# A change to a kernel

A Trainium2 kernel in raw Bass. Each change is traced through the code before it is run; then its result is given, and at the end why.

## The inputs

From the reference program:

~~~python
D_MODEL = 1024
BATCH = 1
SEQ = 256
DEPTH = 2
MOBA_HEAD_DIM = 128
MOBA_HEADS = D_MODEL // (2 * MOBA_HEAD_DIM)
MOBA_BLOCK = 256
MOBA_TOPK = 3
MOBA_QBLOCK = 32
GLA_DV = 128
GLA_HEADS = D_MODEL // (2 * GLA_DV)
GLA_DK = GLA_DV // 2
GLA_GATE_RANK = 16
GLA_GATE_NORM = 16.0
GLA_CHUNK = 64
GDN_DK = 128
GDN_DV = 128
GDN_HEADS = D_MODEL // GDN_DV
GDN_CONV = 4
GDN_CHUNK = 64
RPE_BUCKETS = 32
RPE_MAX_DIST = 2048
N_EXPERTS = 64
TOP_K = 6
N_GROUPS = 8
TOPK_GROUPS = 4
D_EXPERT = 256
D_SHARED = 256
ROUTED_SCALE = 2.5
MOE_BLOCK = 128
DEEPNORM_ALPHA = float((2 * DEPTH) ** 0.25)
DEEPNORM_BETA = float((8 * DEPTH) ** -0.25)
LN_EPS = 1e-5
NORM_EPS = 1e-6
N_EVEN = (DEPTH + 1) // 2
N_ODD = DEPTH // 2
MOBA_W = MOBA_HEADS * MOBA_HEAD_DIM
GLA_QK_W = GLA_HEADS * GLA_DK
GLA_V_W = GLA_HEADS * GLA_DV
EVEN_SPLITS = (MOBA_W, MOBA_W, MOBA_W, GLA_QK_W, GLA_QK_W, GLA_V_W, GLA_V_W, GLA_GATE_RANK)
EVEN_IN = sum(EVEN_SPLITS)
EVEN_MIX = MOBA_W + GLA_V_W
GRID_W = 64
def setup_inputs(seed=0):
    out = dict(first_inputs(seed))
    for name, value in second_inputs(seed + 1).items():
        if name != "x":
            out[name + "_2"] = value
    return out
def setup_inputs(seed=0):
    import zlib
    import numpy as np
    out = dict(_drawn_inputs(seed))
    spreads = {}
    factors = {'rpe_bias': 4.466,
     'ev_gk_w2': 4.68,
     'ev_gk_b': 8.0,
     'ev_norm': 8.0,
     'od_a_log': 3.877,
     'od_dt_bias': 3.18,
     'od_norm': 21.715,
     'ctx_2': 5.701,
     'b_mod_2': 5.454,
     'pool_scale_2': 5.573,
     'q_norm_g_2': 8.0,
     'k_norm_g_2': 8.0,
     'hy_conv_b_2': 8.0,
     'hy_b1_2': 8.0,
     'hy_b2_2': 5.433,
     'hy_freq_2': 8.0}
    for name, (base, spread) in spreads.items():
        noise = np.random.default_rng([zlib.crc32(name.encode()), seed]).standard_normal(out[name].shape)
        drawn = base * np.exp(spread * noise) if base else spread * noise
        out[name] = jnp.asarray(drawn.astype(out[name].dtype))
    for name, factor in factors.items():
        out[name] = (out[name] * factor).astype(out[name].dtype)
    return out
~~~

## The kernel

This version passes the check below. Parts that the changes do not touch are left out, as marked.

~~~python
import math
from contextlib import ExitStack
import numpy as np
import concourse.bass as bass
from concourse import mybir
F32 = mybir.dt.float32
ACT = mybir.ActivationFunctionType
ALU = mybir.AluOpType
AX = mybir.AxisListType
D = 1024
T = 256
NE = 64
# ... lines 13 to 88 left out
    first = ("ident", "flip", "ones", "eps", "incl", "after", "same", "before", "iota", "level", "hot", "rset")
# ... lines 90 to 96 left out
    return np.concatenate([blk[n] for n in order], 1).astype(np.float32), at, lo
# ... lines 98 to 113 left out
    def up(self, kind, *key):
        name = STAGE.get(kind.split("_")[0], kind)
        s = self.ev.sem(f"{name}_{self.name}")
        self.n[name] = self.n.get(name, 0) + 1
        self.now = (s, self.n[name])
        self.ev.table[kind, key] = self.now
        return s, 1
    def also(self, kind, *key):
        self.ev.table[kind, key] = self.now
    def arrive(self, s, *key):
        self.n[s] = self.n.get(s, 0) + 16
        self.ev.table["landed", key] = (self.ev.sem(s), self.n[s])
        return self.ev.sem(s), 16
# ... lines 127 to 138 left out
        self.ids, self.i, self.freed = list(range(8)), 0, {}
# ... lines 140 to 142 left out
        before = self.freed.get(b, ())
# ... lines 144 to 146 left out
class Slots:
# ... lines 148 to 151 left out
        self.ids, self.i, self.held = list(range(NS)), 0, {}
    def take(self, key):
        s = self.ids[self.i % len(self.ids)]
        self.i += 1
        before = self.held.get(s)
# ... lines 157 to 163 stand in the diff
        def sb(name, shape, dt=F32):
            return ctx.enter_context(nc.sbuf_tensor(name, shape, dt))
# ... lines 166 to 170 left out
        ev = Events(sem)
# ... lines 172 to 188 stand in the diff
        rtS = sb("rtS", [128, 2, 66])
        rtG = sb("rtG", [128, 2, 12])
# ... lines 191 to 195 left out
        wP = sb("wP", [128, 16, 128])
# ... lines 197 to 202 left out
        def F(name, *dims):
            c0, n = tab_at[name]
            v = tab[:, c0:c0 + n]
            return v.rearrange("p (a b) -> p a b", b=dims[-1]) if dims else v
        cond, modb, vec = F("cond", 3, 8), F("modb", 18, 8), F("vec", 11, 8)
# ... lines 208 to 214 stand in the diff
        def S(i, *dims):
            v = slab[:, i, :]
            if len(dims) == 1:
                return v[:, 0:dims[0]]
            if len(dims) == 2:
                return v[:, 0:dims[0] * dims[1]].rearrange("p (a b) -> p a b", b=dims[1])
            return v[:, 0:dims[0] * dims[1] * dims[2]].rearrange("p (a b c) -> p a b c", b=dims[1], c=dims[2])
# ... lines 222 to 225 left out
        def flat(v):
            return v.rearrange("p a b -> p (a b)")
        def pair(v):
            return v.rearrange("p (m n) -> p m n", m=2)
        def mm(e, o, lhsT, rhs, start, stop, skip=False):
            return e.matmul(o, lhsT, rhs, start=start, stop=stop, skip_group_check=skip)
# ... lines 232 to 234 left out
        def afn(e, o, i, fn, scale=1.0, bias=0.0, acc=None):
            return e.activation(o, i, fn, bias=bias, scale=scale, accum_out=acc)
        def ts(e, o, a, s1, s2, op0, op1=None):
            if s2 is None:
                return e.tensor_scalar(o, a, s1, None, op0)
            return e.tensor_scalar(o, a, s1, s2, op0, op1)
        def bank(*key):
            return ps[banks.of.get(key, 0)]
        def fill_bank(e, key, *freed_by):
            b, before = banks.take(key, *freed_by)
            for x in before:
# ... lines 246 to 252 stand in the diff
            s, before = slots.take(key)
            if before is not None:
                e.wait_ge(*on("used", before))
            return s
        def load(e, key, src):
            s = next_slot(e, key)
            e.dma_start(place(s)[:, 0:src.shape[1]], src).then_inc(*Q.arrive(f"w{s}", key))
# ... lines 260 to 301 left out
        def out_pe(e, kind, src, ready, res, between=None):
            take_y(e, ("y_res", res))
            for q in range(4):
                if ready[q] is not None:
                    e.wait_ge(*on(*ready[q]))
# ... lines 307 to 363 stand in the diff
# ... lines 364 to 367 left out
# ... lines 368 to 395 stand in the diff
            for j in range(8):
                i = ts(e, hT[:, j, :], xT[:, j, :], mc(0, 1, j), mc(0, 0, j), ALU.mult, ALU.add)
            i.then_inc(*V.up("e_h"))
            e.wait_ge(*V.now)
            ts(e, xT[:, :, :], xT[:, :, :], ALPHA, None, ALU.mult).then_inc(*V.up("x_scaled"))
# ... lines 401 to 420 left out
        def heads_act(e, kind, x, n, sq, rn, scale, ready, rn_free=None):
# ... lines 422 to 509 left out
# ... lines 510 to 523 stand in the diff
            e.dma_start(scr.ap(), rs_t[0:4, 0, :]).then_inc(*G.arrive("tab", "tab"))
            e.wait_ge(*on("landed", "tab"))
            for qt in range(2):
                src = bass.AP(scr, 128 * (1 - qt), [[1, 128], [512, 4], [1, 256]])
                e.dma_start(hank[:, qt, :, :], src).then_inc(*G.arrive("tab", "hank"))
        def even_pe(e):
            p = fill_bank(e, ("e_tab",), ("e_tabc",))
            e.wait_ge(*on("landed", "in"))
            mm(e, p[0:4, :], rpe33, K("hot")[0:33, :], True, True).then_inc(*P.up("e_tab"))
# ... lines 533 to 540 stand in the diff
# ... lines 541 to 544 left out
# ... lines 545 to 550 stand in the diff
# ... lines 551 to 563 left out
# ... lines 564 to 571 stand in the diff
# ... lines 572 to 574 left out
            for m in range(2):
                p = fill_bank(e, ("g_a", m), ("g_am", m))
                for h in (0, 2, 1, 3):
# ... lines 578 to 580 left out
                    t = mm(e, p[:, h * 128:h * 128 + 128], gke[po:po + 64, j, m * 128:m * 128 + 128],
# ... lines 582 to 591 stand in the diff
# ... lines 592 to 604 left out
                if c:
                    e.wait_ge(*on("g_st", c - 1))
                    for h in (0, 2, 1, 3):
# ... lines 608 to 612 left out
# ... lines 613 to 621 stand in the diff
                e.wait_ge(*on("e_proj", i))
                afn(e, dst, bank("e_proj", i)[:, :], ACT.Copy, scale=scale).then_inc(*C.up("e_ev", i))
            proj(0, flat(e_qk[:, 0:2, :]), 128 ** -0.5)
# ... lines 625 to 632 stand in the diff
                    acc=stat[:, 1, q:q + 1]).then_inc(*C.up("e_ex", q))
            for h in range(4):
                e.wait_ge(*on("e_pv", h))
                afn(e, e_mix[:, h, :], bank("e_pv", h)[:, 0:256], ACT.Copy).then_inc(*C.up("e_mx", h))
# ... lines 637 to 646 left out
# ... lines 647 to 664 stand in the diff
            def proj(i, dst, rows=128, cols=512, tokens=False):
# ... lines 666 to 684 stand in the diff
                                negate=True).then_inc(*V.up("e_max", q))
                e.wait_ge(*on("e_ex", q))
# ... lines 687 to 692 stand in the diff
# ... lines 693 to 697 left out
            ts(e, gz, gz, 0.0, None, ALU.min).then_inc(*V.up("dve"))
# ... lines 699 to 701 left out
            ts(e, gz, gz, 1.0 / 16, None, ALU.mult).then_inc(*V.up("dve"))
            e.wait_ge(*V.now)
            e.tensor_tensor_scan(flat(gb), K("rset"), flat(gz), 0.0, ALU.mult, ALU.add).then_inc(*V.up("dve"))
            e.wait_ge(*V.now)
# ... lines 706 to 713 stand in the diff
            e.tensor_tensor(gkn, e_gqk[:, 2:4, :], ge2, ALU.mult).then_inc(*V.up("g_k"))
            e.wait_ge(*on("g_tr"))
            e.tensor_copy(flat(gknt), bank("g_tr")[:, :]).then_inc(*V.up("g_kt"))
            for m in range(2):
# ... lines 718 to 727 stand in the diff
                    e.wait_ge(*on("g_o", c))
                    e.wait_ge(*on("g_st", c - 1))
                for j in range(2):
# ... lines 731 to 733 left out
                    else:
                        t = e.scalar_tensor_tensor(g_st[:, j, :], g_st[:, j, :], g_dl[:, j * 4 + c:j * 4 + c + 1], u,
# ... lines 736 to 743 stand in the diff
                t = afn(e, gate[:, i:i + 2, :], gate[:, i:i + 2, :], ACT.Silu)
# ... lines 745 to 882 left out
        def moe_sp(e, l, before):
            load(e, ("m_rt", l), A["router"][l])
# ... lines 885 to 892 stand in the diff
                    for x in (2 * q, 2 * q + 1):
                        key = ("m_w", l, x, part)
                        s = next_slot(e, key)
                        if q < 2 and s >= NS:
                            for b in before:
                                e.wait_ge(*on(*b))
                        src = A["moe_d"][l, x] if part == "d" else A["moe_gu"][l, x, part // 4]
                        e.dma_start(place(s), src).then_inc(*Q.arrive(f"w{s}", key))
            slots.ids, slots.i = list(range(NS)), 0
            over(e, l, over_sp, Q)
# ... lines 903 to 1140 left out
        d_tm, d_tt, d_pm = S(1, 16, 128), S(2, 16, 128), wP
        d_kc, d_st, d_vn = S(7, 16, 128), S(1, 8, 128), S(4, 8, 128)
# ... lines 1143 to 1149 stand in the diff
            return v.rearrange("p (a b) -> p a b", a=4)
        def delta_sp(e):
# ... lines 1152 to 1166 stand in the diff
                mm(e, p[:, m * 8:m * 8 + 8], K("incl"), d_g[:, m, :], True, True)
                mm(e, p[:, 16 + m * 8:24 + m * 8], K("same"), d_g[:, m, :], True, True)
            for c in (0, 2, 1, 3):
# ... lines 1170 to 1172 left out
                t = mm(e, p[:, 32 + c * 8:40 + c * 8], ones[po:po + 64, :], d_g[po:po + 64, c // 2, :], True, True)
# ... lines 1174 to 1184 stand in the diff
                for j, g, h, m in tiles(i):
# ... lines 1186 to 1188 left out
                e.wait_ge(*on("d_cv", 8 + i))
# ... lines 1190 to 1205 stand in the diff
                for j, g, h, m in tiles(i):
# ... lines 1207 to 1210 left out
            for i in range(4):
                p = fill_bank(e, ("d_gr", i), ("d_ge", i))
                for j, g, h, m in tiles(i):
# ... lines 1214 to 1221 stand in the diff
                    e.wait_ge(*(on("d_tt", lv - 1, i) if lv else on("d_at", i)))
# ... lines 1223 to 1225 left out
                for i in range(4):
# ... lines 1227 to 1229 left out
                    for j, g, h, m in tiles(i):
                        x = d_tt[:, g, :] if lv else ident
                        mm(e, p[:, j * 128:j * 128 + 128], x, d_pm[:, g, :], True, True)
# ... lines 1233 to 1249 stand in the diff
# ... lines 1250 to 1256 left out
            for c in range(4):
                m, off = c // 2, (c % 2) * 64
                if c:
                    for i in range(2):
                        p = bank("d_va", c, i)
                        e.wait_ge(*on("d_st", c - 1, i))
                        for j in range(4):
                            h = 4 * i + j
# ... lines 1265 to 1291 left out
        def delta_act(e):
# ... lines 1293 to 1313 left out
            for i in range(4):
                e.wait_ge(*on("d_proj", 12 + i))
                afn(e, d_gate[:, 2 * i:2 * i + 2, :], pair(bank("d_proj", 12 + i)[:, :]), ACT.Copy).then_inc(
# ... lines 1317 to 1320 left out
# ... lines 1321 to 1358 stand in the diff
                    ACT.Copy).then_inc(*C.up("d_oT", c))
            gate_act(e, "d_n", d_oT, d_gate, 8, ("d_oT", 3))
        def delta_dve(e):
# ... lines 1362 to 1380 left out
            ts(e, d_tz, d_qq, 2.0, None, ALU.mult)
            chain(ts(e, d_g, d_g, 0.0, None, ALU.max))
# ... lines 1383 to 1388 stand in the diff
                e.wait_ge(*on("d_raw", n))
                for k in range(4):
# ... lines 1391 to 1397 left out
# ... lines 1398 to 1403 stand in the diff
            for i in range(4):
                e.wait_ge(*on("h_rn", "d_q", i))
# ... lines 1406 to 1417 stand in the diff
# ... lines 1418 to 1421 left out
# ... lines 1422 to 1437 stand in the diff
# ... lines 1438 to 1441 left out
# ... lines 1442 to 1452 stand in the diff
# ... lines 1453 to 1455 left out
                for i in range(4):
                    e.wait_ge(*on("d_u", lv, i))
                    for kind, b, x in (("d_tm", "d_u", d_tm), ("d_tt", "d_u2", d_tt)):
                        o = x[:, 4 * i:4 * i + 4, :]
# ... lines 1460 to 1467 stand in the diff
# ... lines 1468 to 1471 left out
                if c < 3:
                    if c:
                        e.wait_ge(*on("d_sq", c))
                    for i in range(2):
                        e.wait_ge(*on("d_up", c, i))
                        for j in range(4):
# ... lines 1478 to 1481 left out
                            else:
                                t = e.scalar_tensor_tensor(d_st[:, h, :], d_st[:, h, :],
# ... lines 1484 to 1492 stand in the diff
            g1, rs = comb[:, 2 + w, :], rs_t[:, w, 0:256]
# ... lines 1494 to 1506 left out
        a_q, a_k, a_v = S(0, 8, 256), S(1, 8, 256), S(2, 4, 256)
        a_av, a_ag, a_bg = S(2, 8, 256)[:, 4:6, :], S(2, 8, 256)[:, 6:8, :], S(3, 8, 256)
# ... lines 1509 to 1523 left out
        def attn_pe(e):
            rstd_pe(e, "ax", S(7, 8, 256))
            rstd_pe(e, "ac", S(6, 8, 256))
            e.wait_ge(*on("n_h", "ax"))
# ... lines 1528 to 1533 stand in the diff
                e.wait_ge(*on("n_h", "ac"))
                for o, src in ((0, a_hc), (1, hT)):
                    p = fill_bank(e, key + (o,), (key[0] + "c", o))
                    for m in range(2):
                        for k in range(8):
                            a1, a2 = (u[:, k, m * 128:m * 128 + 128], src[:, k, :]) if key[0] == "a_k" else \
                                (src[:, k, m * 128:m * 128 + 128], u[:, k, :])
# ... lines 1541 to 1546 stand in the diff
            for i, (x, j, ready) in enumerate(A_ROT):
                p = fill_bank(e, ("a_rot", i), ("a_roped", i))
                e.wait_ge(*on(*ready))
# ... lines 1550 to 1601 left out
        def attn_act(e):
# ... lines 1603 to 1630 left out
            afn(e, a_bg[:, 0:6, :], a_bg[:, 0:6, :], ACT.Silu).then_inc(*C.up("a_gate"))
# ... lines 1632 to 1636 left out
                sin_act(e, i)
# ... lines 1638 to 1647 stand in the diff
                    o = x[:, 2 * i:2 * i + 2, :]
# ... lines 1649 to 1729 left out
# ... lines 1730 to 1736 stand in the diff
# ... lines 1737 to 1739 left out
# ... lines 1740 to 1746 stand in the diff
        y_PQ, y_yt = S(1, 8, 256)[:, 0:4, :], S(1, 8, 256)[:, 4:6, :]
        DC, DS, CT, ST, FC, FS = (pair(K(n)) for n in ("dc", "ds", "dct", "dst", "fc", "fs"))
        Y_FILT = [(m, dr, o, hf) for m in range(2) for dr in range(2) for o in range(2) for hf in range(2)]
# ... lines 1750 to 1949 left out
        def hyena_dve(e):
# ... lines 1951 to 2023 left out
            for i in range(4):
                o = u[:, 2 * i:2 * i + 2, :]
                e.tensor_tensor(o, xT[:, 2 * i:2 * i + 2, :], bc(rs_t[:, 0, 0:256], 2), ALU.mult).then_inc(
# ... lines 2027 to 2031 left out
# ... lines 2032 to 2045 stand in the diff
# ... lines 2046 to 2092 left out
            program(Unwritten())
# ... lines 2094 to 2100 stand in the diff
            sp_program(e)
        @block.gpsimd
        def _(e):
            pool_program(e)
        @block.scalar
        def _(e):
            act_program(e)
        @block.vector
        def _(e):
            dve_program(e)
        @block.tensor
        def _(e):
# ... lines 2113 to 2119 stand in the diff
        f = np.zeros((128, a.shape[1]), np.float32)
        f[0:a.shape[0]] = a
        fields[name] = f
# ... lines 2123 to 2144 left out
    put("hw1", v["hy_w1_2"][0])
# ... lines 2146 to 2152 stand in the diff
        n += a.shape[1]
    return np.concatenate(list(fields.values()), 1), at
def packed(v):
    out = {}
    def columns(w, a, b):
# ... lines 2158 to 2169 stand in the diff
# ... lines 2170 to 2204 left out
~~~

## The check

Each version is built for the chip and then run in the instruction-level simulator with its race detector on. The run must end, and the outputs must be finite and agree with the reference within bounds. A version can fail by a data race, a semaphore race, a deadlock, NaN or inf, wrong values, a read of memory that it has not written, or a refusal by the build. The simulator fills memory that was never written with NaN and refuses most reads of bytes that still belong to an earlier tile.

## Change 1, to the kernel above

~~~diff
--- before.py
+++ after.py
@@ -157,7 +157,7 @@
         self.held[s] = key
         self.of[key] = s
         return s, before
-NS = 6
+NS = 4
 def build(nc, A, out, at, lo, tab_at):
     ctx = ExitStack()
     with ctx:
@@ -172,17 +172,17 @@
         P, C, V, G, Q = (Ticks(ev, n) for n in ("pe", "act", "dve", "pool", "sp"))
         on = ev.at
         banks, slots = Banks(), Slots()
-        wbuf = sb("wbuf", [128, NS, 2048])
+        wbuf = sb("wbuf", [128, 6, 2048])
         cst = sb("cst", [128, A["consts"].shape[1]])
         tab = sb("tab", [128, A["table"].shape[1]])
         xT = sb("xT", [128, 8, T])
         hT = sb("hT", [128, 8, T])
         slab = sb("slab", [128, 9, 2048])
-        cz = sb("cz", [128, 2, 8, 32])
+        cs = sb("cs", [128, 3, 8])
         misc = sb("misc", [128, 2048])
         mods = sb("mods", [128, 18, 8])
         modc = sb("modc", [128, 2, 8])
-        kc_x = sb("kc_x", [128, 2, 512])
+        acc = sb("acc", [128, 2, 1024])
         rs_t = sb("rs_t", [128, 2, 512])
         comb = sb("comb", [128, 4, 8])
         warm = sb("warm", [1, 1])
@@ -208,7 +208,7 @@
         conv_w, colv, hyf = F("conv"), F("cols"), F("hyf")
         rpe33, gkw2, poolw = F("rpe")[0:33, :], F("gkw2")[0:16, :], F("poolw", 2, 64)
         hw1, hw2, rtb, adt = F("hw1")[0:33, :], F("hw2")[0:64, :], F("rtb", 2, 64), F("adt", 2, 8)
-        pick = F("pick")
+        one_f = F("one")
         ident, flip, ones = K("ident"), K("flip"), K("ones")
         eps5, eps6 = K("eps")[:, 0:1], K("eps")[:, 1:2]
         one_c = K("eps")[:, 2:3]
@@ -246,7 +246,7 @@
                 e.wait_ge(*on(*x))
             return ps[b]
         def place(s):
-            return wbuf[:, s, :] if s < NS else (S(7, 2048), S(8, 2048), flat(wP[:, :, :]))[s - NS]
+            return wbuf[:, s, :] if s < 6 else (S(7, 2048), S(8, 2048), flat(wP[:, :, :]))[s - 6]
         def unit(key, a, b):
             return place(slots.of.get(key, 0))[:, 0:a * b].rearrange("p (a b) -> p a b", b=b)
         def next_slot(e, key):
@@ -307,57 +307,54 @@
                 down(e, (kind, q), [src[:, 2 * q, :], src[:, 2 * q + 1, :]], q == 0, q == 3)
                 if q == 1 and between is not None:
                     between()
-        TASKS = [(s_, hf, 6 * l, False) for l in range(2) for s_ in range(6) for hf in range(2)]
-        TASKS += [(s_, hf, 12 + 3 * l, l == 0 and s_ < 2) for l in range(2) for s_ in range(3) for hf in range(2)]
-        def ada_sp(e, n):
-            for q in range(2):
-                load(e, ("ada", n, q), A["ada"][n, q])
-        def ada_first(e, n):
-            base = TASKS[n][2]
-            p = fill_bank(e, ("ada_row", n), ("ada_cp", n))
-            if n == 0:
-                e.wait_ge(*on("ca"))
-            for q in range(2):
-                e.wait_ge(*on("landed", ("ada", n, q)))
-                u = unit(("ada", n, q), 4, 512)
-                for i in range(4):
-                    t = mm(e, p[32 * i:32 * i + 32, :], cz[:, 0 if base < 12 else 1, 4 * q + i, :], u[:, i, :], q == 0,
-                           q == 1, True)
-                t.then_inc(*P.up("ada_row", n, q))
-                P.also("used", ("ada", n, q))
-        def ada_second(e, n):
-            half = TASKS[n][1]
+        TASKS = [(r, 0, False) for r in range(12)] + [(12, 1, False), (13, 1, False), (14, 1, False), (12, 2, True),
+                                                      (13, 2, True), (15, 1, False), (16, 1, False), (17, 1, False)]
+        E_ADA, D_ADA, A_ADA = range(2, 8), range(8, 17), range(17, 20)
+        def ada_at(n, q):
+            return flat(unit(("ada", n, q), 1, 2048)) if n < 2 else wbuf[:, 4 + q % 2, :]
+        def ada_steps(e, tasks):
+            for n in tasks:
+                c, total = TASKS[n][1], acc[:, n % 2, :]
+                for k in range(8):
+                    q, i = k // 2, k % 2
+                    w = ada_at(n, q)[:, i * 1024:i * 1024 + 1024]
+                    if i == 0:
+                        e.wait_ge(*on("landed", ("ada", n, q)))
+                    if k == 0:
+                        if n > 1:
+                            e.wait_ge(*on("ada_col", n - 2))
+                        t = ts(e, total, w, cs[:, c, 0:1], None, ALU.mult)
+                    else:
+                        e.wait_ge(*on("ada_sum", n, k - 1))
+                        t = e.scalar_tensor_tensor(total, w, cs[:, c, k:k + 1], total, ALU.mult, ALU.add)
+                    t.then_inc(*V.up("ada_sum", n, k))
+                    V.also("used", ("ada", n, q))
+                    yield k
+        def some(steps, n):
+            for _ in range(n):
+                next(steps)
+        def ada_pool(e, tasks, *ready):
+            for x in ready:
+                e.wait_ge(*on(*x))
+            for n in tasks:
+                for q in range(4):
+                    if n > tasks[0] or q > 1:
+                        e.wait_ge(*on("used", ("ada", n - (q < 2), (q + 2) % 4)))
+                    e.dma_start(wbuf[:, 4 + q % 2, :], A["ada"][TASKS[n][0], q]).then_inc(
+                        *G.arrive(f"ada_w{q % 2}", ("ada", n, q)))
+        def ada_pe(e, n):
             p = fill_bank(e, ("ada_col", n), ("mods", n))
-            l0 = 64 * half
-            e.wait_ge(*on("ada_cp", n))
+            e.wait_ge(*on("ada_sum", n, 7))
             for k in range(8):
-                t = mm(e, p[l0:l0 + 64, 2 * k:2 * k + 2], kc_x[:, n % 2, k * 64:k * 64 + 64], pick, True, True, True)
+                t = mm(e, p[:, k:k + 1], acc[:, n % 2, k * 128:k * 128 + 128], one_f, True, True, True)
             t.then_inc(*P.up("ada_col", n))
-        ada_open = [None]
-        def ada_pe(e, n):
-            ada_first(e, n)
-            if ada_open[0] is not None:
-                ada_second(e, ada_open[0])
-            ada_open[0] = n
-        def ada_pe_end(e):
-            ada_second(e, ada_open[0])
-            ada_open[0] = None
-        def ada_act(e, n):
-            e.wait_ge(*on("ada_row", n, 1))
-            if n > 1:
-                e.wait_ge(*on("ada_col", n - 2))
-            afn(e, kc_x[:, n % 2, :], bank("ada_row", n)[:, :], ACT.Copy).then_inc(*C.up("ada_cp", n))
         def ada_dve(e, n):
-            s, half, base, ctx_too = TASKS[n]
-            l0 = 64 * half
-            pv = bank("ada_col", n)[l0:l0 + 64, 0:16].rearrange("p (j v) -> p j v", v=2)
-            one = 1.0 if s in (1, 4) and (base < 12 or s == 1) else 0.0
+            r, _, of_ctx = TASKS[n]
+            one = 1.0 if r in (1, 4, 7, 10, 13, 16) else 0.0
+            dst = modc[:, r - 12, :] if of_ctx else mods[:, r, :]
             e.wait_ge(*on("ada_col", n))
-            if ctx_too:
-                e.scalar_tensor_tensor(modc[l0:l0 + 64, s, :], pv[:, :, 1], one, modb[l0:l0 + 64, base + s, :],
-                                       ALU.add, ALU.add)
-            e.scalar_tensor_tensor(mods[l0:l0 + 64, base + s, :], pv[:, :, 0], one, modb[l0:l0 + 64, base + s, :],
-                                   ALU.add, ALU.add).then_inc(*V.up("mods", n))
+            e.scalar_tensor_tensor(dst, bank("ada_col", n)[:, 0:8], one, modb[:, r, :], ALU.add, ALU.add).then_inc(
+                *V.up("mods", n))
         def mc(base, s, j):
             return mods[:, base + s, j:j + 1]
         def vc(i, j):
@@ -368,28 +365,25 @@
         def start_sp(e):
             e.dma_start(tab[:, :], A["table"]).then_inc(*Q.arrive("in_tab", "tab_in"))
             e.dma_start(flat(xT[:, :, :]), A["xT"]).then_inc(*Q.arrive("in_x", "x"))
-            for n in range(4):
-                ada_sp(e, n)
+            for n in range(2):
+                for q in range(4):
+                    load(e, ("ada", n, q), A["ada"][n, q])
             e.dma_start(cst[:, 0:lo], A["consts"][:, 0:lo]).then_inc(*Q.arrive("in", "in"))
         def start_act(e):
             e.wait_ge(*on("landed", "tab_in"))
-            e.wait_ge(*on("cz"))
-            afn(e, cz[:, 0, :, 0:1], cond[:, 0, :].unsqueeze(2), ACT.Silu)
-            afn(e, cz[:, 1, :, 0:2].rearrange("p k s -> p s k"), cond[:, 1:3, :], ACT.Silu).then_inc(*C.up("ca"))
-            for n in range(4):
-                ada_act(e, n)
+            afn(e, cs[:, :, :], cond, ACT.Silu).then_inc(*C.up("ca"))
         def start_pool(e):
             e.memset(raw[:, :, :, 0:3], 0.0).then_inc(*G.up("raw"))
             e.memset(rtS[:, :, :], -2e38)
             e.memset(rtG[:, :, :], -2e38).then_inc(*G.up("sent"))
             e.dma_start(cst[:, lo:], A["consts"][:, lo:]).then_inc(*G.arrive("c2", "late"))
         def start_pe(e):
-            for n in range(4):
+            for n in range(2):
                 ada_pe(e, n)
-            ada_pe_end(e)
         def start_dve(e):
-            e.memset(cz[:, :, :, :], 0.0).then_inc(*V.up("cz"))
-            for n in range(4):
+            e.wait_ge(*on("ca"))
+            some(ada_steps(e, range(2)), 16)
+            for n in range(2):
                 ada_dve(e, n)
             e.wait_ge(*on("landed", "x"))
             e.wait_ge(*V.now)
@@ -510,14 +504,10 @@
         E_UNITS = ((0, 256, 1), (256, 256, 1), (512, 256, 1), (768, 256, 1), (1024, 256, 0), (1280, 256, 0),
                    (1536, 256, 1), (1792, 256, 1), (2048, 256, 0), (2304, 256, 0), (2560, 256, 1), (2816, 256, 1),
                    (3072, 16, 1))
-        E_ADA = ((4, 7), (7, 10), (10, 13), (13, 16), (16, 19), (19, 22))
         def even_sp(e):
             for i in range(12):
                 load(e, ("e_proj", i), A["ev_in"][i])
             load(e, ("e_proj", 12), A["ev_glr"])
-            for a, b in E_ADA:
-                for n in range(a, b):
-                    ada_sp(e, n)
             load_out(e, "e_out", A["ev_out"])
         def even_pool(e):
             e.wait_ge(*on("e_tabc"))
@@ -533,8 +523,8 @@
             e.wait_ge(*on("e_h"))
             for i, (c0, n, f) in enumerate(E_UNITS):
                 (proj_f if f else proj_t)(e, ("e_proj", i), n, hT, ("e_ev", i))
-            for n in range(*E_ADA[0]):
-                ada_pe(e, n)
+                if i in (4, 7, 9, 12):
+                    ada_pe(e, {4: 2, 7: 3, 9: 4, 12: 5}[i])
             for q in range(8):
                 h, qt = q // 2, q % 2
                 p = fill_bank(e, ("e_sc", q), ("e_ex", q))
@@ -545,6 +535,7 @@
                 if q == 0:
                     e.wait_ge(*on("landed", "hank"))
                 mm(e, p[:, 0:256], flip, hank[:, qt, h, :], False, True).then_inc(*P.up("e_sc", q))
+            ada_pe(e, 6)
             for h in range(4):
                 p = fill_bank(e, ("e_tr", h), ("e_pt", h))
                 e.wait_ge(*on("e_pr", 2 * h + 1))
@@ -564,8 +555,7 @@
             for j in range(2):
                 t = mm(e, p[:, j * 256:j * 256 + 256], gkw2[:, j * 128:j * 128 + 128], e_glr[0:16, :], True, True)
             t.then_inc(*P.up("g_lin"))
-            for n in range(*E_ADA[1]):
-                ada_pe(e, n)
+            ada_pe(e, 7)
             p = fill_bank(e, ("g_tr",), ("g_kt",))
             e.wait_ge(*on("g_k"))
             for m in range(2):
@@ -582,10 +572,6 @@
                            gqe[po:po + 64, j, m * 128:m * 128 + 128], True, True)
                     if h >= 2:
                         t.then_inc(*P.up("g_a", m, h))
-                for n in range(*E_ADA[2 + m]):
-                    ada_pe(e, n)
-            for n in range(*E_ADA[4]):
-                ada_pe(e, n)
             for c in range(4):
                 m, off = c // 2, (c % 2) * 64
                 p = fill_bank(e, ("g_o", c), ("g_oT", c))
@@ -613,9 +599,6 @@
                         if h >= 2:
                             t.then_inc(*P.up("g_o", c))
             heads_pe(e, "g_n", 4, S(8, 8, 256))
-            for n in range(*E_ADA[5]):
-                ada_pe(e, n)
-            ada_pe_end(e)
             out_pe(e, "e_out", e_mix, (("e_mx", 1), ("e_mx", 3), ("g_mix", 0), ("g_mix", 1)), "r0")
         def even_act(e):
             def proj(i, dst, scale=1.0):
@@ -625,8 +608,6 @@
             proj(2, flat(e_qk[:, 4:6, :]))
             proj(6, flat(e_gqk[:, 0:2, :]), 0.125)
             proj(10, flat(e_gg[:, 0:2, :]))
-            for n in range(*E_ADA[0]):
-                ada_act(e, n)
             for q in range(8):
                 e.wait_ge(*on("e_max", q))
                 afn(e, e_P[:, q, :], bank("e_sc", q)[:, 0:256], ACT.Exp, bias=stat[:, 0, q:q + 1],
@@ -647,18 +628,11 @@
             afn(e, gz, gb, ACT.Exp)
             afn(e, gez, gb, ACT.Exp, scale=-1.0)
             afn(e, ge2, ge2, ACT.Exp).then_inc(*C.up("g_ex"))
-            for n in range(*E_ADA[1]):
-                ada_act(e, n)
-            for m in range(3):
-                for n in range(*E_ADA[2 + m]):
-                    ada_act(e, n)
             for c in range(4):
                 e.wait_ge(*on("g_o", c))
                 afn(e, g_oT[:, :, c * 64:c * 64 + 64],
                     bank("g_o", c)[:, 0:256].rearrange("p (h i) -> p h i", h=4), ACT.Copy).then_inc(*C.up("g_oT", c))
             gate_act(e, "g_n", g_oT, e_gg, 4, ("g_oT", 3))
-            for n in range(*E_ADA[5]):
-                ada_act(e, n)
         def even_dve(e):
             e.wait_ge(*on("e_tab"))
             e.tensor_copy(rs_t[0:4, 0, :], bank("e_tab")[0:4, :]).then_inc(*V.up("e_tabc"))
@@ -666,19 +640,32 @@
                 e.wait_ge(*on("e_proj", i))
                 p = bank("e_proj", i)[0:rows, 0:cols]
                 e.tensor_copy(dst, pair(p) if tokens else p).then_inc(*V.up("e_ev", i))
+            steps = ada_steps(e, E_ADA)
+            some(steps, 3)
             e.wait_ge(*on("e_proj", 1))
             ts(e, flat(e_qk[:, 2:4, :]), bank("e_proj", 1)[:, :], 128 ** -0.5, None, ALU.mult).then_inc(
                 *V.up("e_ev", 1))
+            some(steps, 5)
             proj(3, flat(e_qk[:, 6:8, :]))
+            some(steps, 3)
             proj(4, e_v[:, :, 0:256], tokens=True)
+            some(steps, 3)
             proj(5, e_v[:, :, 256:512], tokens=True)
+            ada_dve(e, 2)
+            some(steps, 5)
             proj(7, flat(e_gqk[:, 2:4, :]))
+            some(steps, 3)
             proj(8, e_gv[:, :, 0:256], tokens=True)
+            ada_dve(e, 3)
+            some(steps, 3)
             proj(9, e_gv[:, :, 256:512], tokens=True)
+            some(steps, 7)
+            ada_dve(e, 4)
             proj(11, flat(e_gg[:, 2:4, :]))
+            some(steps, 4)
             proj(12, e_glr[0:16, :], 16, 256)
-            for n in range(E_ADA[0][0], E_ADA[0][1] - 1):
-                ada_dve(e, n)
+            ada_dve(e, 5)
+            some(steps, 4)
             for q in range(8):
                 e.wait_ge(*on("e_sc", q))
                 e.tensor_reduce(stat[:, 0, q:q + 1], bank("e_sc", q)[:, 0:256], AX.X, ALU.max,
@@ -687,6 +674,8 @@
                 e.reciprocal(stat[:, 2, q:q + 1], stat[:, 1, q:q + 1]).then_inc(*V.up("e_pr", q, 0))
                 e.wait_ge(*V.now)
                 ts(e, e_P[:, q, :], e_P[:, q, :], stat[:, 2, q:q + 1], None, ALU.mult).then_inc(*V.up("e_pr", q))
+                some(steps, 1)
+            ada_dve(e, 6)
             for h in range(4):
                 e.wait_ge(*on("e_tr", h))
                 e.tensor_copy(flat(e_PT[:, 2 * h:2 * h + 2, :]), bank("e_tr", h)[:, :]).then_inc(*V.up("e_pt", h))
@@ -706,8 +695,7 @@
             b4 = gb.rearrange("p j (c i) -> p (j c) i", i=64)
             e4 = ge2.rearrange("p j (c i) -> p (j c) i", i=64)
             e.tensor_tensor(e4, b4[:, :, 63:64].broadcast_to([128, 8, 64]), b4, ALU.subtract).then_inc(*V.up("g_b"))
-            for n in range(E_ADA[1][0] - 1, E_ADA[1][1] - 1):
-                ada_dve(e, n)
+            ada_dve(e, 7)
             e.wait_ge(*on("g_ex"))
             e.tensor_tensor(gqe, e_gqk[:, 0:2, :], gz, ALU.mult)
             e.tensor_tensor(gke, e_gqk[:, 2:4, :], gez, ALU.mult)
@@ -718,10 +706,6 @@
                 e.wait_ge(*on("g_a", m, 3))
                 e.tensor_tensor(g_aT[:, 4 * m:4 * m + 4, :], bank("g_a", m)[:, :].rearrange("p (h i) -> p h i", h=4),
                                 bc(K("incl"), 4), ALU.mult).then_inc(*V.up("g_am", m))
-                for n in range(E_ADA[2 + m][0] - 1, E_ADA[2 + m][1] - 1):
-                    ada_dve(e, n)
-            for n in range(E_ADA[4][0] - 1, E_ADA[4][1] - 1):
-                ada_dve(e, n)
             for c in range(3):
                 e.wait_ge(*on("g_u", c))
                 if c:
@@ -736,8 +720,6 @@
                                                    ALU.mult, ALU.add)
                 t.then_inc(*V.up("g_st", c))
             gate_dve(e, "g_n", g_oT, e_gg, e_mix[:, 4:8, :], 4, cv1("evn"), "g_mix")
-            for n in range(E_ADA[5][0] - 1, E_ADA[5][1]):
-                ada_dve(e, n)
         def gate_act(e, kind, oT, gate, n, ready):
             heads_act(e, kind, oT, n, S(8, 8, 256), S(8, 8, 256), 1.0 / 128, lambda i: ready)
             for i in range(0, n, 2):
@@ -885,8 +867,8 @@
             load(e, ("m_shg", l), A["sh_gu"][l, 0])
             load(e, ("m_shu", l), A["sh_gu"][l, 1])
             load(e, ("m_shd", l), A["sh_d"][l])
-            slots.ids, slots.i = [slots.ids[(slots.i + i) % NS] for i in range(NS)] + [NS, NS + 1, NS + 2], 0
-            for s in range(NS, NS + 3):
+            slots.ids, slots.i = [slots.ids[(slots.i + i) % NS] for i in range(NS)] + list(range(NS, 9)), 0
+            for s in range(NS, 9):
                 slots.held.pop(s, None)
             for q in range(NP):
                 for part in (0, 4, "d"):
@@ -1143,7 +1125,6 @@
         d_oT = flat(wP[:, :, :]).rearrange("p (a b) -> p a b", b=256)
         d_mix = S(0, 8, 256)
         D_CONV = [(s, i) for s in range(3) for i in range(4)]
-        D_ADA = ((22, 24), (24, 26), (26, 28), (28, 30), (30, 32), (32, 34), (34, 36))
         def tiles(i):
             return [(j, 4 * i + j, 2 * i + j // 2, j % 2) for j in range(4)]
         def four(v):
@@ -1152,15 +1133,14 @@
             load(e, ("d_ba",), A["od_ba"])
             for n in range(16):
                 load(e, ("d_proj", n), A["od_in"][n])
-            for a, b in D_ADA:
-                for n in range(a, b):
-                    ada_sp(e, n)
             load_out(e, "d_out", A["od_out"])
         def delta_pe(e):
             e.wait_ge(*on("n_h", "m0"))
             proj_t(e, ("d_ba",), 16, hT, ("d_bac",))
             for n in range(16):
                 proj_f(e, ("d_proj", n), 256, hT, ("d_raw", n))
+                if n in (6, 10, 13, 15):
+                    ada_pe(e, {6: 8, 10: 9, 13: 10, 15: 11}[n])
             p = fill_bank(e, ("d_cum",), ("d_cumr",))
             e.wait_ge(*on("d_g"))
             for m in range(2):
@@ -1174,11 +1154,8 @@
                 if c >= 2:
                     t.then_inc(*P.up("d_cum", c))
             heads_pe(e, "d_q", 8, S(4, 8, 256))
-            for n in range(*D_ADA[0]):
-                ada_pe(e, n)
             heads_pe(e, "d_k", 8, S(4, 8, 256))
-            for n in range(*D_ADA[1]):
-                ada_pe(e, n)
+            ada_pe(e, 12)
             for i in range(4):
                 p = fill_bank(e, ("d_kt", i), ("d_ktc", i))
                 e.wait_ge(*on("d_kn", i))
@@ -1190,16 +1167,14 @@
                 for j, g, h, m in tiles(i):
                     t = tr(e, p[:, j * 128:j * 128 + 128], d_v[:, h, m * 128:m * 128 + 128])
                 t.then_inc(*P.up("d_vt", i))
-            for n in range(*D_ADA[2]):
-                ada_pe(e, n)
+            ada_pe(e, 13)
             for i in range(4):
                 p = fill_bank(e, ("d_de", i), ("d_dex", i))
                 e.wait_ge(*on("d_gm", i))
                 for j, g, h, m in tiles(i):
                     t = mm(e, p[:, j * 128:j * 128 + 128], d_gm[:, i, j, :], K("incl"), True, True)
                 t.then_inc(*P.up("d_de", i))
-            for n in range(*D_ADA[3]):
-                ada_pe(e, n)
+            ada_pe(e, 14)
             for i in range(4):
                 p = fill_bank(e, ("d_kk", i), ("d_at", i))
                 p2 = fill_bank(e, ("d_kq", i), ("d_qk", i))
@@ -1214,8 +1189,7 @@
                     t = mm(e, p[:, j * 128:j * 128 + 128], d_g[:, m, h:h + 1].broadcast_to([128, 128]), K("incl"),
                            True, True)
                 t.then_inc(*P.up("d_gr", i))
-            for n in range(*D_ADA[4]):
-                ada_pe(e, n)
+            ada_pe(e, 15)
             for lv in range(6):
                 for i in range(4):
                     p = fill_bank(e, ("d_x", lv, i), ("d_pm", lv, i))
@@ -1233,17 +1207,13 @@
                         t = mm(e, p2[:, j * 128:j * 128 + 128], d_pm[:, g, :], x, True, True)
                     t.then_inc(*P.up("d_u", lv, i))
                 if lv == 2:
-                    for n in range(*D_ADA[5]):
-                        ada_pe(e, n)
+                    ada_pe(e, 16)
             for i in range(4):
                 p = fill_bank(e, ("d_kc", i), ("d_kcc", i))
                 e.wait_ge(*on("d_tt", 5, i))
                 for j, g, h, m in tiles(i):
                     t = mm(e, p[:, j * 128:j * 128 + 128], d_kg[:, g, :], d_tt[:, g, :], True, True)
                 t.then_inc(*P.up("d_kc", i))
-            for n in range(*D_ADA[6]):
-                ada_pe(e, n)
-            ada_pe_end(e)
             def values(c):
                 m, off = c // 2, (c % 2) * 64
                 for i in range(2):
@@ -1321,38 +1291,25 @@
             afn(e, d_egc, d_egc, ACT.Exp)
             afn(e, d_een, d_een, ACT.Exp)
             afn(e, d_dl, bank("d_cum")[:, 32:64], ACT.Exp).then_inc(*C.up("d_cumr"))
-            for n in range(*D_ADA[0]):
-                ada_act(e, n)
             heads_act(e, "d_k", d_k, 8, S(4, 8, 256), S(5, 8, 256), 1.0, lambda i: ("d_cv", 4 + i),
                       lambda i: ("d_qn", i))
-            for n in range(*D_ADA[1]):
-                ada_act(e, n)
             for i in range(4):
                 e.wait_ge(*on("d_kt", i))
                 afn(e, flat(d_ke[:, 4 * i:4 * i + 4, :]), bank("d_kt", i)[:, :], ACT.Copy).then_inc(*C.up("d_ktc", i))
                 e.wait_ge(*on("d_vt", i))
                 afn(e, flat(d_vt[:, 4 * i:4 * i + 4, :]), bank("d_vt", i)[:, :], ACT.Copy).then_inc(*C.up("d_vtc", i))
-            for n in range(*D_ADA[2]):
-                ada_act(e, n)
             for i in range(4):
                 e.wait_ge(*on("d_de", i))
                 afn(e, flat(d_dt[:, 4 * i:4 * i + 4, :]), bank("d_de", i)[:, :], ACT.Exp).then_inc(*C.up("d_dex", i))
-            for n in range(*D_ADA[3]):
-                ada_act(e, n)
             for i in range(4):
                 e.wait_ge(*on("d_gr", i))
                 if i > 1:
                     e.wait_ge(*on("d_qe", i - 2))
                 afn(e, rs_t[:, i % 2, :], bank("d_gr", i)[:, :], ACT.Exp).then_inc(*C.up("d_ge", i))
-            for k in (4, 5):
-                for n in range(*D_ADA[k]):
-                    ada_act(e, n)
             for i in range(4):
                 e.wait_ge(*on("d_kc", i))
                 afn(e, flat(d_kc[:, 4 * i:4 * i + 4, :]), bank("d_kc", i)[:, :], ACT.Copy, scale=-1.0).then_inc(
                     *C.up("d_kcc", i))
-            for n in range(*D_ADA[6]):
-                ada_act(e, n)
             for c in range(4):
                 e.wait_ge(*on("d_o", c))
                 afn(e, d_oT[:, :, c * 64:c * 64 + 64], bank("d_o", c)[:, :].rearrange("p (h i) -> p h i", h=8),
@@ -1383,6 +1340,7 @@
             chain(e.tensor_tensor(d_g, d_g, d_tz, ALU.add))
             chain(e.tensor_tensor(d_g, d_g, bc(d_ea, 2), ALU.mult))
             ts(e, d_g, d_g, -1.0, None, ALU.mult).then_inc(*V.up("d_g"))
+            steps = ada_steps(e, D_ADA)
             for n, (s, i) in enumerate(D_CONV):
                 o = (d_q, d_k, d_v)[s][:, 2 * i:2 * i + 2, :]
                 j0 = s * 8 + 2 * i
@@ -1398,6 +1356,12 @@
                     if k < 3:
                         chain(t)
                 t.then_inc(*V.up("d_acc", n))
+                some(steps, 2)
+                if n in (8, 11):
+                    ada_dve(e, 8 if n == 8 else 9)
+            some(steps, 8)
+            ada_dve(e, 10)
+            some(steps, 8)
             e.wait_ge(*on("d_cum", 3))
             chain(e.tensor_copy(d_egc, bank("d_cum")[:, 0:16]))
             e.tensor_tensor(d_een, bank("d_cum")[:, 16:32], d_egc, ALU.subtract).then_inc(*V.up("d_eg"))
@@ -1406,12 +1370,14 @@
                 x = d_q[:, 2 * i:2 * i + 2, :]
                 e.scalar_tensor_tensor(x, x, 128 ** -0.5, S(5, 8, 256)[:, 2 * i:2 * i + 2, :], ALU.mult,
                                        ALU.mult).then_inc(*V.up("d_qn", i))
-            ada_tail_dve(e, D_ADA[0], first=True)
+                some(steps, 2)
+            ada_dve(e, 11)
             for i in range(4):
                 e.wait_ge(*on("h_rn", "d_k", i))
                 x = d_k[:, 2 * i:2 * i + 2, :]
                 e.tensor_tensor(x, x, S(5, 8, 256)[:, 2 * i:2 * i + 2, :], ALU.mult).then_inc(*V.up("d_kn", i))
-            ada_tail_dve(e, D_ADA[1])
+                some(steps, 2)
+            ada_dve(e, 12)
             for i in range(4):
                 e.wait_ge(*on("d_ktc", i))
                 if i == 0:
@@ -1422,16 +1388,18 @@
                 for j, g, h, m in tiles(i):
                     t = ts(e, d_ke[:, g, :], d_ke[:, g, :], d_een[:, m * 8 + h:m * 8 + h + 1], None, ALU.mult)
                 t.then_inc(*V.up("d_kge", i))
-            ada_tail_dve(e, D_ADA[2])
+            ada_dve(e, 13)
             for i in range(4):
                 for j, g, h, m in tiles(i):
                     t = ts(e, d_gm[:, i, j, :], K("after"), d_g[:, m, h:h + 1], None, ALU.mult)
                 t.then_inc(*V.up("d_gm", i))
+                some(steps, 1)
             for i in range(4):
                 x = d_dt[:, 4 * i:4 * i + 4, :]
                 e.wait_ge(*on("d_dex", i))
                 e.tensor_tensor(x, x, bc(K("incl"), 4), ALU.mult).then_inc(*V.up("d_dt", i))
-            ada_tail_dve(e, D_ADA[3])
+                some(steps, 1)
+            ada_dve(e, 14)
             for i in range(4):
                 p, p2 = bank("d_kk", i), bank("d_kq", i)
                 e.wait_ge(*on("d_kq", i))
@@ -1442,11 +1410,12 @@
                 t.then_inc(*V.up("d_at", i))
                 e.tensor_tensor(flat(d_qk[:, 4 * i:4 * i + 4, :]), p2[:, :], flat(d_dt[:, 4 * i:4 * i + 4, :]),
                                 ALU.mult).then_inc(*V.up("d_qk", i))
+                some(steps, 2)
             for i in range(4):
                 e.wait_ge(*on("d_ge", i))
                 x = flat(d_q[:, 2 * i:2 * i + 2, :])
                 e.tensor_tensor(x, x, rs_t[:, i % 2, :], ALU.mult).then_inc(*V.up("d_qe", i))
-            ada_tail_dve(e, D_ADA[4])
+            ada_dve(e, 15)
             for lv in range(6):
                 mask = K("level")[:, lv * 128:(lv + 1) * 128]
                 for i in range(4):
@@ -1460,8 +1429,7 @@
                         e.tensor_tensor(o, o if lv else bc(ident, 4), four(bank(b, lv, i)[:, :]),
                                         ALU.subtract).then_inc(*V.up(kind, lv, i))
                 if lv == 2:
-                    ada_tail_dve(e, D_ADA[5])
-            ada_tail_dve(e, D_ADA[6], last=True)
+                    ada_dve(e, 16)
             for c in range(4):
                 m, off = c // 2, (c % 2) * 64
                 for i in range(2):
@@ -1484,9 +1452,6 @@
                                                            d_dl[:, c * 8 + h:c * 8 + h + 1], u, ALU.mult, ALU.add)
                         t.then_inc(*V.up("d_st", c, i))
             gate_dve(e, "d_n", d_oT, d_gate, d_mix, 8, cv1("odn"), "d_mix")
-        def ada_tail_dve(e, span, first=False, last=False):
-            for n in range(span[0] - (0 if first else 1), span[1] - (0 if last else 1)):
-                ada_dve(e, n)
         def rms_dve(e, kind, src, base, gi, dst, ready, mcols=None, u=None):
             w = 0 if mcols is None else 1
             u = S(8, 8, 256) if u is None else u
@@ -1528,6 +1493,8 @@
             for key in A_UNITS:
                 if key[0] not in ("a_k", "a_v"):
                     proj_f(e, key, 256, hT, (key[0] + "c",) + key[1:])
+                    if key in (("a_q", 1), ("a_bg", 2)):
+                        ada_pe(e, 17 if key[0] == "a_q" else 19)
                     continue
                 u = unit(key, 8, 256)
                 e.wait_ge(*on("landed", key))
@@ -1541,6 +1508,8 @@
                             t = mm(e, p[:, m * 256:m * 256 + 256], a1, a2, k == 0, k == 7)
                     t.then_inc(*P.up(*key, o))
                 P.also("used", key)
+                if key[0] == "a_v":
+                    ada_pe(e, 18)
             heads_pe(e, "a_q", 6, S(7, 8, 256))
             heads_pe(e, "a_k", 4, S(7, 8, 256))
             e.wait_ge(*on("landed", "late"))
@@ -1638,10 +1607,16 @@
         def attn_dve(e):
             rms_dve(e, "ax", xT, 12, 8, hT, lambda i: ("n_x", "m1", i))
             rms_dve(e, "ac", a_cT, 12, 8, a_hc, lambda i: ("landed", "ctx"), modc, a_cT)
+            steps = ada_steps(e, A_ADA)
+            some(steps, 16)
+            ada_dve(e, 17)
             for key, dst in (("a_k", a_k), ("a_v", a_v)):
                 for o in range(2):
                     e.wait_ge(*on(key, o))
                     e.tensor_copy(flat(dst[:, 2 * o:2 * o + 2, :]), bank(key, o)[:, :]).then_inc(*V.up(key + "c", o))
+                some(steps, 4)
+            ada_dve(e, 18)
+            ada_dve(e, 19)
             for kind, x, n, g in (("a_q", a_q, 3, "qn"), ("a_k", a_k, 2, "kn")):
                 for i in range(n):
                     e.wait_ge(*on("h_rn", kind, i))
@@ -1730,7 +1705,7 @@
             t.then_inc(*V.up("y_res", "r3"))
         raw3 = misc[:, 0:2 * 516].rearrange("p (r m n) -> p r m n", r=2, m=2)
         y_hd = misc[0:64, 0:1536].rearrange("p (a n) -> p a n", a=6)
-        y_w3, y_w3b = flat(wP[0:64, :, :]), flat(kc_x[0:64, :, :])
+        y_w3, y_w3b = flat(wP[0:64, :, :]), acc[0:64, 0, :]
         y_hs, y_hd2 = [S(0, 1536), S(1, 1536)], [S(2, 1536), S(3, 1536)]
         y_f = [[S(7, 1536), S(8, 1536)], [S(4, 1536), S(5, 1536)]]
         zz = cst[:, at["level"][0]:at["level"][0] + 1536]
@@ -1740,7 +1715,7 @@
         y_fin = y_z[:, 6:8, :]
         y_zt = pair(flat(wP[:, 0:12, :]))
         y_Z = [S(8, 1536), zz]
-        y_t1, y_t2 = flat(kc_x[:, :, :])[:, 0:768], flat(rs_t[:, :, :])[:, 0:768]
+        y_t1, y_t2 = acc[:, 0, 0:768], flat(rs_t[:, :, :])[:, 0:768]
         y_r = misc[:, 1536:2048].rearrange("p (a b) -> p a b", a=2)
         y_YR = [flat(hT[:, :, :])[:, 0:768], flat(hT[:, :, :])[:, 768:1536]]
         y_YI = [misc[:, 0:768], misc[:, 768:1536]]
@@ -2032,14 +2007,18 @@
         def sp_program(e):
             start_sp(e)
             even_sp(e)
-            moe_sp(e, 0, (("n_x", "r0", 3), ("n_h", "r0")))
+            moe_sp(e, 0, (("n_x", "r0", 3), ("n_h", "r0"), ("ada_sum", 7, 7)))
             delta_sp(e)
-            moe_sp(e, 1, (("n_x", "r1", 3), ("n_h", "r1")))
+            moe_sp(e, 1, (("n_x", "r1", 3), ("n_h", "r1"), ("ada_sum", 16, 7)))
             attn_sp(e)
             hyena_sp(e)
         def pool_program(e):
             start_pool(e)
+            e.wait_ge(*on("ca"))
             even_pool(e)
+            ada_pool(e, E_ADA)
+            ada_pool(e, D_ADA, ("n_h", "m0"))
+            ada_pool(e, A_ADA, ("n_c", "m1", 0))
             hyena_pool(e)
         def pe_program(e):
             start_pe(e)
@@ -2094,7 +2073,6 @@
         ev.begin(False)
         banks.begin()
         slots.begin()
-        ada_open[0] = None
         block = ctx.enter_context(nc.Block())
         @block.sync
         def _(e):
@@ -2113,7 +2091,6 @@
             pe_program(e)
 COLS = {}
 def small_table(v):
-    p = np.arange(128)
     fields = {}
     def put(name, a):
         a = np.asarray(a, np.float32)
@@ -2146,7 +2123,7 @@
     put("hw2", v["hy_w2_2"][0])
     put("rtb", np.broadcast_to(v["moe_router_b"].reshape(1, 128), (128, 128)))
     put("adt", np.broadcast_to(np.concatenate([v["od_a_log"], v["od_dt_bias"]], 1), (128, 16)))
-    put("pick", p[:, None] % 32 == np.arange(2)[None, :])
+    put("one", np.ones((128, 1)))
     at, n = {}, 0
     for name, a in fields.items():
         at[name] = (n, a.shape[1])
@@ -2158,12 +2135,12 @@
         return w.reshape(128, 8, -1, 256)[:, :, a // 256:b // 256].transpose(2, 0, 1, 3).reshape(-1, 128, 2048)
     def rows(w):
         return w.reshape(-1, 2, 128, 128, 8).transpose(0, 2, 1, 4, 3).reshape(-1, 128, 2048)
-    def half_sections(w):
-        w = w.reshape(-1, 128, 2, 4, w.shape[-1] // 1024, 2, 64, 8)
-        return w.transpose(0, 4, 5, 2, 1, 3, 7, 6).reshape(-1, 2, 128, 2048)
+    def sections(w):
+        w = w.reshape(-1, 128, 4, 2, w.shape[-1] // 1024, 128, 8)
+        return w.transpose(0, 4, 2, 1, 3, 6, 5).reshape(-1, 4, 128, 2048)
     out["xT"] = v["x"][0].T.reshape(128, 2048)
     out["ctxT"] = v["ctx_2"][0].T.reshape(128, 2048)
-    out["ada"] = np.concatenate([half_sections(v["ada_w"]), half_sections(v["w_mod_2"])])
+    out["ada"] = np.concatenate([sections(v["ada_w"]), sections(v["w_mod_2"])])
     ev = v["ev_w_in"][0]
     out["ev_in"] = columns(ev[:, 0:3072], 0, 3072)
     out["ev_glr"] = ev[:, 3072:3088].reshape(128, 128)
~~~

### Trace

1. Hunks, in order.
- `NS` goes 6→4; `wbuf` keeps six slots, and slots 4 and 5 become a Pool ring.
- `cz`/`kc_x` become `cs` [128,3,8] and `acc` [128,2,1024]; table field `pick` becomes `one`.
- The 36 half-tasks on the PE become 20 tasks: a DVE weighted sum into `acc`, then a column sum on PE.
- start, even, delta and attn have `ada_pe`, `ada_dve` and `some(steps, n)` re-placed; ACT copies of ada go, and so do its SP loads in even and delta.
- moe gets `range(NS, 9)` and new `before` entries.
- hyena names `y_w3b` and `y_t1` move to `acc[:, 0]`.
- `pool_program` gains three `ada_pool` calls; packing becomes `sections`.

2. Is the layout right? Row = 8p + 2q + i in `sections`, so k = 2q+i matches `cs[:, c, k]` with `q, i = k // 2, k % 2`. The transpose (0,4,2,1,3,6,5) gives each partition i·1024 + j·128 + pp. `acc[:, n % 2, k * 128:...]` as lhsT against `one_f` yields p[pp, j], which is the partition and column that `mods[:, r, j]` held before (half·64+l equals pp). The rows are 12+6 = 18, q is 4. Values match.

3. Are the tasks right? r 0..11 use cond 0; 12..17 use cond 1; n=15 and 16 use cond 2 and write `modc[:, 0]` and `[:, 1]` with `modb[:, r]`. Old `one` applied at s=1,4 of each six and s=1 of each three: r = 1,4,7,10,13,16, and 13 for ctx too. Identical.

4. Start. Loads (0,0..3) take slots 0..3; (1,q) waits `used` of (0,q), recorded at k=2q+1 since `V.also` overwrites at each k. DVE waits `ca`, ACT waits only `tab_in`. No circle. PE reads `one_f` after `ada_sum`, which follows `ca` and the landed table. `some(...,16)` is exactly n=0,1. Only mods 0 and 1 feed `hT`.

5. DVE hazards in `ada_steps`: k>0 waits `ada_sum(n,k-1)`, so the in-place RAW has a semaphore, which the Trainium skill on VectorE requires. k=0 waits `ada_col(n-2)`, so PE has read that half of `acc`. All operands start at partition 0, so no quadrant problem. The [128,1] scalar is fp32. The matmuls are single, none accumulates, so eight starts in one bank only clear bits: data stays, as the PSUM page states.

6. The Pool ring. First task: q=0,1 go to slots 4,5 unwaited; q=2 waits used(n,0), q=3 used(n,1); next task's q=0 waits used(n-1,2). Semaphore `ada_w0` therefore has one DMA in flight: each next one follows a DVE use, which followed the landing. Bytes at E_ADA's start: nobody holds slots 4,5 because `Slots` hands out 0..3.

7. Even, by counts on DVE: 3+5 finish n=2 before proj 3; 3+3 put n=3 at k=5 by proj 5; `ada_dve(2)` needs `ada_pe(2)` after unit 4, whose sum is done. Five more finish n=3 and start n=4 (wait col 2, present). PE's `ada_pe(3)` after unit 7 needs sum 3, done before proj 7 on DVE. 3+3 give n=4 complete plus n=5 k=0 (col 3 already awaited). 7 finish n=5; `ada_dve(4)` needs unit 9's `ada_pe(4)`, sum 4 present. 4+4 make n=6 (40 steps), the q loop makes n=7 (48). PE `ada_pe(6)` follows all scores, `ada_dve(6)` follows the q loop. Banks: eight fills after `ada_col 2` is unit 10, needing mods 2, issued before proj 7. `ada_col 5` is reused by score 7, mods 5 having been issued. No cycle.

8. Even on Pool: `even_pool` waits `e_tabc`, which is DVE's first instruction there, ahead of the first step. That closes the question of Pool starving DVE.

9. moe. ids become four rotated slots plus 4..8; `s >= NS` within q<2 (twelve loads) covers the first use of all five extra slots, with `("ada_sum", 7, 7)` proving slots 4,5 are read out. `place(6..8)` gives S7, S8, wP as before. The first four expert loads now wait on router and three shared units; the PE's use order there is left out.

10. Delta. Pool waits `n_h m0` before reusing slots 4,5; that hT follows the MoE result, whose full PE chain is left out. Convs: 24 steps make n=8,9,10, finished at convs 3, 7, 11. `ada_pe(8)` after unit 6 needs conv 3, which needs unit 3. `ada_pe(9)` after unit 10 needs conv 7. `ada_pe(10)` after unit 13 needs conv 11. Then 8+8 (n=11,12; col 9, col 10 present). d_qn makes n=13 (col 11, after unit 15). d_kn makes n=14: its k=0 waits col 12, queued after `heads_pe d_k`, whose visible inputs are `d_cv` and `d_qn`, not `d_kn`. 4+4 make n=15, 2×4 make n=16 (col 14 awaited by `ada_dve(14)`). Total 72 = 9×8. `ada_pe(16)` and `ada_dve(16)` both sit after lv 2. Closed.

11. Attention. 16 steps make n=17,18; cols 15,16 exist. `ada_pe(17)` is after `a_q 1`; n=19 runs 4 steps after a_k and 4 after a_v, k=0 waiting col 17. `ada_pe(19)` sits after `a_bg 2` and needs sum 19, hence a_v's copies. The order of `A_UNITS` is left out; with a_bg last it drains.

12. New lifetime: `acc[:, 0]` is used by n=18 as late as attention, while `y_w3b` is loaded there for the filters. Formerly `kc_x` was dead since delta. Which queue loads it is left out. On SP after `attn_sp`, four-slot back-pressure would put it late, behind uses of attention units. On Pool, the last printed wait is used(19,1), i.e. DVE n=19 k=3, which does not order PE's read in `ada_pe(18)`. A further wait could stand in the unseen lines, so this remains an exposure and not a finding.

13. Space: cz→cs frees 1952 bytes, kc_x→acc adds 4096, one table column (4 bytes) goes: 2140 bytes more per partition. The total cannot be formed.

14. Weighing. Counts, layouts, ring and bank order all close on printed lines. The riskiest access is the reuse of `acc[:, 0]` as `y_w3b`; within the ada chain itself `e.wait_ge(*on("ada_col", n - 2))` closes reuse. The forecast is a pass, with a data race at `y_w3b` as the main alternative.

Verdict before the run: it passes the check (chance of passing: 66 in 100).

### Result

The version failed with a data race.

~~~text
RaceCondition: Single-core race (core 0)
READ(slab) without proper synchronization with prior op WRITE(slab) which is Activation instruction #248, but this READ is only synchronized with Activation instructions through #247.
Prior Instruction I-2917 : ACT Activation wait:S[delta_pe]>=91 out=[dt.float32@slab_set+15872:[[18432, 128], [1, 512]]] in=[dt.float32@ps7_set:[[512, 128], [1, 512]], 0, -1, 0] func=ActivationFunctionType.Copy  update:S[delta_act]++1
Current Instruction I-15987 :  PE Matmult out=[dt.float32@ps6_set+33024:[[512, 64], [1, 128]]] in=[dt.float32@slab_set+2816:[[18432, 128], [1, 128]], dt.float32@slab_set+15936:[[18432, 128], [1, 64]]] start_tensor_calc=False stop_tensor_calc=False tile_size=(128, 64) tile_position=(0, 64) 
~~~

## Trying a fix

The message sets a PE matmul against Activation #248, synchronized only through #247. The write starts at 15872 = 7·2048 + 12·128 and is 512 wide: `d_kc[:, 12:16, :]`, the copy signalled as `d_kcc` 3. The matmul reads 15936, which is `d_kc[:, 12, 64:128]`, and 2816, which is `d_st[:, 6, :]`: chunk 1, `i` = 1, head 6. That block's printed wait is only `d_st`. Bank refills likely reach `d_kcc` 2 but not 3. Before the change, `ada_pe` over `D_ADA[6]` and `ada_pe_end` made PE wait for `ada_cp` ticks that ACT raised after `d_kcc` 3. Deleting that group removed the ordering. PE must wait for `d_kcc` 3 before the state products. A wait at the reader covers every group and later chunk without delaying `values(0)` in program order. No other printed `d_kc` reader needs it.

~~~diff
--- before.py
+++ after.py
@@ -1228,4 +1228,5 @@
                 m, off = c // 2, (c % 2) * 64
                 if c:
+                    e.wait_ge(*on("d_kcc", 3))
                     for i in range(2):
                         p = bank("d_va", c, i)
~~~

ACT's `d_kcc` 3 needs only the `d_kc` matmuls, which PE issued earlier, so the wait adds no circle. Its count covers all four copies and stays reached for chunks 2 and 3. No bank, slot or byte changes. The run had not reached attention and hyena: the reuse of `acc[:, 0]` as `y_w3b`, loaded by a left-out line, may still race with `ada_pe(18)`. That is the main remaining doubt. Chance of passing: 77 in 100.

The patched version passed the check.

The run confirms that the race is gone and that no later fault shows in this check, the `y_w3b` reuse included; the patched version was not run on a chip. The patch cures the fault with a slightly coarse wait: in chunk 1, `i` = 0 reads groups 0, 2, 4 and 6 and needs `d_kcc` 1, yet waits for 3. A wait for `2 * i + 1` inside the loop would be narrower. The racing matmul and the call of `values(0)` stand in left-out lines: the message gives the matmul's operands, but that `values(0)` comes before the new wait is not shown.

## Why change 1 failed

The Trainium skill's overview says that engines run in parallel and synchronize only through semaphores. DVE's `d_st` update waits for PE's own `d_up`, and the message shows that neither follows from ACT's `d_kcc` 3, so the printed wait could not order the read. Until the change, `ada_second` supplied the order by waiting for `ada_cp`. A chip could therefore read stale `d_kc`. No chip run is shown.

The trace in hindsight. Step 10 went wrong. It recounted the DVE steps in delta, 72 = 9·8, and ended with "Closed", but it treated the removed ada blocks only as work to be rescheduled. It never listed the waits that left with them.

The hunk after `t.then_inc(*P.up("d_kc", i))` deletes the last ada block on PE, and the ACT hunk deletes the matching `ada_act` loop straight after the copies. Asking which printed waits now stand between those copies and the read in the chunk loop leaves only `fill_bank`, which orders PE no further than the evacuation that freed its bank, and `on("d_st", c - 1, i)`, which comes from DVE.

Step 14 lists counts, layouts, ring and bank order as closed, and none of these is the fault, but the list has no entry for the removed waits. Its forecast of a pass was therefore wrong, and so was its choice of `y_w3b` as the riskiest access. The exposure in step 12 was not the reported fault. The patched version leaves those lines alone and passes the check, so nothing shown makes it a fault.

To carry over. When a change removes work that holds waits, list every wait in the removed block and ask which later access on that engine relied on it for anything that the signalling engine did before it raised the count. A wait that frees a PSUM bank orders an SBUF copy only up to the copy it names.
